# A change to a kernel

A Trainium2 kernel in raw Bass. Each change is traced through the code before it is run; then its result is given, and at the end why.

## The inputs

From the reference program:

~~~python
D_MODEL = 1024
BATCH = 1
SEQ = 1024
DEPTH = 1
MIX_WIDTH = 512
N_BRANCH = 4
MLA_HEADS = 8
QK_NOPE = 64
QK_ROPE = 32
V_HEAD = 64
Q_LORA = 384
KV_LORA = 256
ROPE_THETA = 10000.0
Q_BLOCK = 128
POOL_WINDOWS = (2, 4, 8, 16)
POOL_GROUP = MIX_WIDTH // 4
SSD_HEADS = 8
SSD_HEADDIM = 64
SSD_GROUPS = 2
SSD_STATE = 64
SSD_CHUNK = 128
CONV_WIDTH = 4
SSD_XBC = SSD_HEADS * SSD_HEADDIM + 2 * SSD_GROUPS * SSD_STATE
LRU_BLOCKS = 8
LRU_BLOCK = MIX_WIDTH // LRU_BLOCKS
LRU_C = 8.0
D_FF = 4 * D_MODEL
PLE_DIM = 256
EPS = 1e-6
SPLIT_SIZES = (Q_LORA, KV_LORA, QK_ROPE,
               MIX_WIDTH,
               MIX_WIDTH, SSD_XBC, SSD_HEADS,
               MIX_WIDTH, MIX_WIDTH,
               N_BRANCH * D_MODEL)
IN_COLS = sum(SPLIT_SIZES)
GRID_W = 64
CTX_LEN = 256
CHUNK = 64
GLA_HEADS = 4
GLA_DK = 64
GLA_DV = 128
GLA_GATE_RANK = 16
GLA_GATE_TAU = 16.0
RET_HEADS = 4
RET_DK = 128
RET_DV = 128
RET_GAMMA_EXP0 = 5
ROPE_BASE = 10000.0
N_EXPERTS = 16
EXPERT_FF = 1408
def setup_inputs(seed=0):
    out = dict(first_inputs(seed))
    for name, value in second_inputs(seed + 1).items():
        if name != "x":
            out[name + "_2"] = value
    return out
def setup_inputs(seed=0):
    import zlib
    import numpy as np
    out = dict(_drawn_inputs(seed))
    spreads = {}
    factors = {'q_norm': 8.0,
     'kv_norm': 8.0,
     'ssd_conv_b': 7.222,
     'lru_conv_b': 3.253,
     'lru_b_a': 64.0,
     'lru_b_i': 64.0,
     'g_ple': 7.845,
     'norm1_w_2': 4.745,
     'gla_gate_b_2': 5.283,
     'gla_norm_w_2': 8.0,
     'ret_norm_w_2': 8.0,
     'norm2_w_2': 6.914}
    for name, (base, spread) in spreads.items():
        noise = np.random.default_rng([zlib.crc32(name.encode()), seed]).standard_normal(out[name].shape)
        drawn = base * np.exp(spread * noise) if base else spread * noise
        out[name] = jnp.asarray(drawn.astype(out[name].dtype))
    for name, factor in factors.items():
        out[name] = (out[name] * factor).astype(out[name].dtype)
    return out
~~~

## The kernel

This version passes the check below. Parts that the changes do not touch are left out, as marked.

~~~python
from contextlib import ExitStack
import numpy as np
import concourse.bass as bass
from concourse import mybir
F32 = mybir.dt.float32
F32R = mybir.dt.float32r
I32 = mybir.dt.int32
U32 = mybir.dt.uint32
ALU = mybir.AluOpType
AF = mybir.ActivationFunctionType
AX = mybir.AxisListType
EPS = 1e-6
T = 1024
# ... lines 14 to 36 left out
    def bank(self, b, *event):
        was = self.holder.get(b, ("none",))
        self.holder[b] = event
        return self(*was)
class Sem:
    def __init__(self, count, sem, by):
        self.count, self.sem, self.by, self.n, self.total = count, sem, by, 0, by
    def up(self, *event):
        self.n += self.by
        if event:
            self.count.at[event] = (self.sem, self.n)
        return self.sem, self.by
    @property
    def now(self):
        return self.sem, max(self.n, self.by)
    @property
    def end(self):
        return self.sem, self.total
class Dry:
    def wait_ge(self, sem, value):
        return self
    def then_inc(self, sem, by):
        return self
# ... lines 60 to 90 left out
def program(nc, I, out):
    ctx = ExitStack()
    on = Count()
    sems = {}
    def sem(name, by=1):
        sems[name] = Sem(on, ctx.enter_context(nc.semaphore(name)), by)
        return sems[name]
    def dma_sem(name):
        return sem("dma_" + name, 16)
    base = {}
    def sb(name, n, dt=F32, c=ctx, p=128):
        base[name] = nc.sbuf_base
        return c.enter_context(nc.sbuf_tensor(name, [p, n], dt))[:, :]
    def scratch(name, shape):
        return nc.dram_tensor(name, shape, F32, kind="Internal").ap()
    D_u = scratch("D_u", [22, 128, T])
    D_g = scratch("D_g", [32, 128, T])
    D_y = scratch("D_y", [16, 128, T])
    D_dt = scratch("D_dt", [8, T])
    D_xb = scratch("D_xb", [8, 128, T])
    D_v = scratch("D_v", [29, 128, 1280])
    D_o = scratch("D_o", [8, 128, T])
# ... lines 113 to 118 stand in the diff
    warm = sb("warm", 1)
    bank = [ctx.enter_context(nc.psum_tensor(f"bank{i}", [128, 512], F32))[:, :] for i in range(8)]
    def pr(name, i=0, n=1):
        return par[:, PO[name][0] + i:PO[name][0] + i + n]
    def cn(name, a=0, b=None):
        o, n = CO[name]
        src, o = (con, o) if o < NCON1 else (con2[0], o - NCON1)
        return src[:, o + a:o + (n if b is None else b)]
    ident, ones = cn("ident"), cn("ones")
    def half(h):
        return slice(h * 512, h * 512 + 512)
# ... lines 130 to 134 left out
    WH, WL = sb("WH", 2048, F32R), sb("WL", 2048, F32R)
    WR = sb("WR", 3 * 1024)
    stg = sb("stg", 2048)
    res = sb("res", 8 * T)
    aq2 = sb("aq2", 2 * T)
    acq, ac2 = aq2[:, 0:T], aq2[:, T:2 * T]
    md = sb("md", 96)
    mod = md.rearrange("p (m s) -> p m s", s=2)
    cs_ = sb("cs_", 24)
    cf = sb("cf", 16)
    sb("XH_pad", 8, c=c1)
    XH, XL = sb("XH", 8 * T, F32R, c1), sb("XL", 8 * T, F32R, c1)
    first = on.first = sem("first").sem
    def xc(j):
        return res[:, j * T:(j + 1) * T]
    def xs(size, hi=None, lo=None, off=0):
        hi, lo = (XH, XL) if hi is None else (hi, lo)
        return lambda k, a, b: (hi[:, off + k * size + a:off + k * size + b], lo[:, off + k * size + a:off + k * size + b])
    tiles = [(I["w_in"][m], 8) for m in range(60)]
    tiles += [(I["w_branch"][m], 4) for m in range(32)] + [(I["w_out"][m], 8) for m in range(8)]
# ... lines 155 to 161 stand in the diff
    N_OUT, N_FF, N_PLE, N_OUT2 = 92, 100, 196, N_IN2 + 29
    NT = len(tiles)
    w_raw = [dma_sem(f"w_raw{i}") for i in range(3)]
    w_hi, w_lo, w_used = sem("w_hi"), sem("w_lo"), sem("w_used")
    def w_load(e, n):
        if n >= NT:
            return
        src, K = tiles[n]
        if n >= 3:
            e.wait_ge(*on("w_lo", n - 3))
        e.dma_start(WR[:, n % 3 * 1024:n % 3 * 1024 + K * 128], src).then_inc(*w_raw[n % 3].up("w_raw", n))
    def w_split_hi(e, n):
        if n >= NT:
            return
        m = tiles[n][1] * 128
        raw, hi = WR[:, n % 3 * 1024:n % 3 * 1024 + m], WH[:, n % 2 * 1024:n % 2 * 1024 + m]
        if n >= 2:
            e.wait_ge(*on("w_used", n - 2))
        e.wait_ge(*on("w_raw", n))
        e.activation(hi, raw, AF.Copy).then_inc(*w_hi.up("w_hi", n))
    def w_split_lo(e, n):
# ... lines 183 to 185 left out
        raw, hi = WR[:, n % 3 * 1024:n % 3 * 1024 + m], WH[:, n % 2 * 1024:n % 2 * 1024 + m]
        e.wait_ge(*on("w_hi", n))
        e.tensor_tensor(WL[:, n % 2 * 1024:n % 2 * 1024 + m], raw, hi.bitcast(F32), ALU.subtract).then_inc(
            *w_lo.up("w_lo", n))
    def gemm_steps(e, n, x, a, b, bk, last, at_k=None):
        K, j = tiles[n][1], n % 2 * 1024
        e.wait_ge(*on("w_lo", n))
        for k in range(K):
            whi, wlo = (w[:, j + k * 128:j + k * 128 + 128] for w in (WH, WL))
            xhi, xlo = x(k, a, b)
# ... lines 196 to 202 left out
        mm.then_inc(*w_used.up("gemm", n, a))
        if last:
            on.at["w_used", n] = on.at["gemm", n, a]
    def gemm(*args):
        for _ in gemm_steps(*args):
            pass
# ... lines 209 to 214 left out
    def rstd_act(e, r, D, n, banks, key):
# ... lines 216 to 218 left out
        for h in range(0, n, 512):
            b, m = banks[h // 512], min(512, n - h)
            e.wait_ge(*on(*key, "sum", h // 512))
            e.activation(r[:, h:h + m], bank[b][:, 0:m], AF.Ln, scale=1.0 / D, bias=cn("eps")).then_inc(
                *act_norm.up(*key, "mean", h // 512))
        for h in range(0, n, 512):
            m = min(512, n - h)
            e.wait_ge(*on(*key, "mean", h // 512))
            e.activation(r[:, h:h + m], r[:, h:h + m], AF.Exp, scale=-0.5).then_inc(
                *act_norm.up(*key, "rstd", h // 512))
    pe_norm, act_norm = sem("pe_norm"), sem("act_norm")
    def join(e, stage):
        for name in ("pe_", "act_", "dve_", "pool_", "dma_"):
            for full, s in sems.items():
                if full.startswith(name + stage):
                    e.wait_ge(*s.end)
# ... lines 235 to 274 stand in the diff
                e.wait_ge(*a0_dve.now)
            e.tensor_tensor(acq, acq, sq[:, j % 2 * T:j % 2 * T + T], ALU.add).then_inc(*a0_dve.up("a0.sum", j))
        def low(h, j):
            if j % 2 == 0:
                o = j * T + h * 512
# ... lines 280 to 285 stand in the diff
                xj = xc(j)[:, half(h)]
                e.scalar_tensor_tensor(xj, xj, pr("g_mix", j), r0[:, half(h)], ALU.mult, ALU.mult).then_inc(
                    *a0_dve.up("a0.x", h, j))
                if j:
                    low(h, j - 1)
        e.wait_ge(*on("a0.cf"))
        e.scalar_tensor_tensor(cf, cf, 1.0, pr("cc", 0, 16), ALU.add, ALU.mult).then_inc(*a0_dve.up())
# ... lines 293 to 299 stand in the diff
                o = j * T + h * 512
                e.wait_ge(*on("a0.hi", h, j))
                e.tensor_tensor(XL[:, o:o + 512], xc(j)[:, half(h)], XH[:, o:o + 512].bitcast(F32),
                                ALU.subtract).then_inc(*a0_pool.up("a0.lo", h, j))
    cM = ExitStack()
    cqv = sb("cqv", 6 * T, c=cM)
    ip_act, ip_dve = sem("act_inproj"), sem("dve_inproj")
# ... lines 307 to 310 left out
    def inproj_pe(e):
        for m in range(60):
            for h in range(2):
                e.wait_ge(*on.bank(h, "ip", m, h))
                at_k = (lambda k: e.wait_ge(*on("a0.lo", h, k))) if m == 0 else None
                for _ in gemm_steps(e, m, xs(T), h * 512, h * 512 + 512, h, h == 1, at_k):
                    yield 2 * m + h
                yield 2 * m + h + 1
    def inproj_act(e):
        for m in range(60):
            for h in range(2):
                if h == 0 or m >= 28:
                    e.wait_ge(*on("gemm", m, h * 512))
# ... lines 324 to 330 left out
    def inproj_dve(e):
        for m in range(60):
            for h in range(2):
                if h == 1 and m < 28:
                    e.wait_ge(*on("gemm", m, 512))
# ... lines 336 to 378 left out
    cq = [cqv[:, j * T:(j + 1) * T] for j in range(3)]
    ckv = [cqv[:, j * T:(j + 1) * T] for j in range(3, 5)]
    krdt = cqv[:, 5 * T:6 * T]
    kr = krdt
    q_, k_ = [qk[:, a * T:(a + 1) * T] for a in range(2)], [qk[:, (2 + a) * T:(3 + a) * T] for a in range(2)]
    SEGS = ((cq, 384, "q_norm"), (ckv, 256, "kv_norm"))
    PROJ = ((q_, uq, 384, 3, cq), (k_, ukv, 256, 2, ckv))
# ... lines 386 to 393 stand in the diff
        join(e, "first")
        e.dma_start(posr[0:1, :], I["positions"]).then_inc(*d_mla[2].up("mla.pos_in"))
        e.dma_start(uqr, I["w_uq"][:, 1536:3072]).then_inc(*d_mla[0].up("mla.uqr"))
        e.dma_start(vw, I["w_ukv"][:, 1024:2048]).then_inc(*d_mla[1].up("mla.vw"))
        e.dma_start(uq, I["w_uq"][:, 0:1536]).then_inc(*d_mla[3].up())
        e.dma_start(ukv, I["w_ukv"][:, 0:1024]).then_inc(*d_mla[3].up("mla.uq"))
        st.upto("a0")
        for h in range(2):
            e.wait_ge(*on("ip", 5, h))
        e.dma_start(D_dt, cqv[32:40, 5 * T:6 * T]).then_inc(*d_dt.up("dt_out"))
        for x in ("ang", "q", "kv", "rope", "v"):
            st.upto("mla", x)
        e.wait_ge(*on("dt_out"))
# ... lines 407 to 409 left out
        for i in range(4):
# ... lines 411 to 414 left out
            e.dma_start(D_y[i], yt).then_inc(*d_y[0].up("y", i))
# ... lines 416 to 514 left out
    def attention_act(e, st):
# ... lines 516 to 518 left out
        e.activation(cosT, tB, AF.Sin, scale=0.5).then_inc(*mla_act.up("mla.trig"))
# ... lines 520 to 531 left out
        for tc in range(8):
            e.wait_ge(*on("mla.vp", tc))
            e.activation(vN[:, tc * 512:tc * 512 + 512], bank[B_S[tc % 2][0]][:, :], AF.Copy).then_inc(
# ... lines 535 to 537 left out
        for a in range(2):
            e.activation(k_[a][64:96, :], kr[64:96, :], AF.Copy).then_inc(*mla_act.up())
# ... lines 540 to 596 left out
        V = mla_dve
# ... lines 598 to 667 left out
        V = mla_dve
# ... lines 669 to 685 left out
        V = mla_dve
# ... lines 687 to 703 left out
        e.activation(t1, t1, AF.Exp, scale=-1.0).then_inc(*A.up(*key, "exp"))
# ... lines 705 to 891 left out
        V = ssd_dve
# ... lines 893 to 907 left out
        A = ssd_act
# ... lines 909 to 962 left out
        V = ssd_dve
# ... lines 964 to 1032 left out
        V = ssd_dve
# ... lines 1034 to 1100 left out
    def lru_act_(e, st):
        A = lru_act
        join(e, "ssd")
        e.wait_ge(*d_y[2].end)
        e.wait_ge(*on("lru.lam"))
        log1p_act(e, A, hb[:, 8:12], hb[:, 12:16], ("lru", "lam"))
        for j in range(4):
            st.upto("lru.gate", j)
            for s, dst in enumerate((lt1, lt2)):
                for k in range(2):
# ... lines 1111 to 1113 left out
                    e.activation(dst[:, half(k)], bank[B_S[s][k]][:, :], AF.Tanh, scale=0.5,
                                 bias=hb[:, 4 * s + j:4 * s + j + 1]).then_inc(*A.up("lru.tanh", j, s, k))
            e.wait_ge(*on("lru.la", j))
            e.activation(tj(av, j), lt1, AF.Exp).then_inc(*A.up())
            e.activation(tj(mv, j), lt1, AF.Tanh, scale=-1.0).then_inc(*A.up("lru.am", j))
# ... lines 1119 to 1123 left out
        for j in range(4):
# ... lines 1125 to 1129 left out
            e.activation(lt1, lt1, AF.Tanh, scale=0.7978845608028654).then_inc(*A.up("lru.gt", j))
        st.upto("lru", "end")
    def lru_dve_(e, st):
        V = lru_dve
# ... lines 1134 to 1144 left out
        for j in range(4):
# ... lines 1146 to 1150 left out
            e.wait_ge(*on("lru.tanh", j, 1, 1))
# ... lines 1152 to 1176 left out
    pl_pe, pl_act, pl_dve = sem("pe_pool"), sem("act_pool"), sem("dve_pool")
# ... lines 1178 to 1187 left out
    def pool_first_sp(e):
        e.dma_start(wp, I["w_pool"]).then_inc(*d_pl[2].up("pl.w"))
# ... lines 1190 to 1213 left out
    def pool_act(e, st):
        for g in range(4):
            st.upto("pool", g)
            for k in range(2):
# ... lines 1218 to 1220 left out
                e.activation(tj(yo, g % 2)[:, half(k)], bank[B_S[g % 2][k]][:, :], AF.Copy,
                             scale=pr("pool_scale", g)).then_inc(*pl_act.up("pl.y", g, k))
    def pool_dve(e, st):
        V = pl_dve
        for g in range(4):
# ... lines 1226 to 1240 left out
            e.tensor_tensor(d[:, 16:32], d[:, 16:32], rw[:, 16:32], ALU.subtract).then_inc(*V.up())
            e.scalar_tensor_tensor(d[:, 32:], cur[:, 32:], 1.0 / (2 << g), rw[:, 32:], ALU.mult, ALU.subtract).then_inc(
                *V.up("pl.d", g))
    c2 = ExitStack()
    yr, gr, mrg = sb("yr", 4 * T, c=c2), sb("gr", 3 * T, c=c2), sb("mrg", 8 * T, c=c2)
    c2.close()
    c2 = ExitStack()
    YH, YL = sb("YH", 8 * T, F32R, c2), sb("YL", 8 * T, F32R, c2)
# ... lines 1249 to 1256 stand in the diff
    pl2_act, pl2_dve, pl2_pool = sem("act_ple"), sem("dve_ple"), sem("pool_ple")
    d_gate = [dma_sem(f"gate{i}") for i in range(3)]
# ... lines 1259 to 1265 stand in the diff
        return stg[:, i % 2 * 512:i % 2 * 512 + 512]
    rN = stg[:, T:2 * T]
    def y_ready(e, b):
        for s in ((d_y[0],), d_yp, (d_y[2],), (d_y[3],))[b]:
            e.wait_ge(*s.end)
    def branch_first_sp(e):
        e.wait_ge(*on("lru.y", 3))
# ... lines 1273 to 1275 left out
        for n in range(2):
            e.wait_ge(*on("u", 28 + n))
            e.dma_start(gr[:, n * T:(n + 1) * T], D_g[n]).then_inc(*d_gate[n].up("br.g", n))
    def branch_sp(e):
# ... lines 1280 to 1283 left out
        for n in range(32):
            b, m = divmod(n, 8)
            w_load(e, 60 + n + 3)
# ... lines 1287 to 1294 left out
        for m in range(8):
            for h in range(2):
                if m:
                    e.wait_ge(*on("wo.ev", m - 1, h))
                e.dma_start(ac2[:, half(h)], I["xT"][m][:, half(h)]).then_inc(*d_xin[h].up("wo.x", m, h))
            w_load(e, N_OUT + m + 3)
    def branch_y_sp(e, b, j):
# ... lines 1302 to 1304 left out
        e.dma_start(tj(yr, n % 4), D_y[n]).then_inc(*d_yin[n % 4].up("br.y", n))
    def branch_pe(e):
        for n in range(32):
            b, m = divmod(n, 8)
            off = b % 2 * 4 * T
            for h in range(2):
                bk = (2 * n + h) % 8
                e.wait_ge(*on.bank(bk, "br.ev", n, h))
                gemm(e, 60 + n, xs(T, off=off), h * 512, h * 512 + 512, bk, h == 1,
                     (lambda k: e.wait_ge(*on("br.ylo", 4 * b + k))) if m + h == 0 else None)
        for m in range(8):
            for h in range(2):
                bk = (2 * m + h) % 8
                e.wait_ge(*on.bank(bk, "wo.ev", m, h))
                gemm(e, N_OUT + m, xs(T), h * 512, h * 512 + 512, bk, h == 1,
                     (lambda k: e.wait_ge(*on("wo.lo", h, k))) if m == 0 else None)
    def branch_y_act(e, b, j):
# ... lines 1322 to 1326 left out
        e.activation(XH[:, o:o + T], tj(yr, n % 4), AF.Copy).then_inc(*br_act.up("br.yhi", n))
    def branch_act(e):
# ... lines 1329 to 1338 left out
        for h in range(2):
            for j in range(8):
# ... lines 1341 to 1343 left out
                e.activation(XH[:, o:o + 512], mrg[:, o:o + 512], AF.Copy).then_inc(*br_act.up("wo.hi", h, j))
# ... lines 1345 to 1350 left out
    def next_hi(e, A, key, nxt, gain, m, h):
        o = m * T + h * 512
        e.wait_ge(*on(key + ".res", m, h))
        e.activation(YH[:, o:o + 512], xc(m)[:, half(h)], AF.Copy, scale=pr(gain, m)).then_inc(*A.up(nxt + ".hi", h, m))
    def next_lo(e, V, nxt, gain, m, h):
        o = m * T + h * 512
        e.wait_ge(*on(nxt + ".hi", h, m))
        e.scalar_tensor_tensor(YL[:, o:o + 512], xc(m)[:, half(h)], pr(gain, m), YH[:, o:o + 512].bitcast(F32),
                               ALU.mult, ALU.subtract).then_inc(*V.up(nxt + ".lo", h, m))
    def sum_sq_act(e, A, key, m, h):
        q = 2 * m + h
        e.wait_ge(*on(key + ".res", m, h))
        if m:
            if q >= 6:
                e.wait_ge(*on(key + ".q_free", q - 4))
            e.activation(q_slot(q), xc(m)[:, half(h)], AF.Square).then_inc(*A.up(key + ".sq", m, h))
        else:
            e.activation(acq[:, half(h)], xc(m)[:, half(h)], AF.Square).then_inc(*A.up(key + ".sq", m, h))
    def branch_dve(e):
        V = br_dve
        join(e, "pool")
        join(e, "inproj")
        def y_lo(b, j):
# ... lines 1374 to 1376 left out
            e.tensor_tensor(XL[:, o:o + T], tj(yr, n % 4), XH[:, o:o + T].bitcast(F32), ALU.subtract).then_inc(
# ... lines 1378 to 1380 left out
        for n in range(32):
# ... lines 1382 to 1386 left out
            for h in range(2):
                bk = (2 * n + h) % 8
                dst = mrg[:, m * T + h * 512:m * T + h * 512 + 512]
                e.wait_ge(*on("gemm", 60 + n, h * 512))
                e.wait_ge(*on("br.g", n))
                e.scalar_tensor_tensor(g_[:, half(h)] if b else dst, g_[:, half(h)], 1.0, bank[bk][:, :], ALU.add,
                                       ALU.mult).then_inc(*V.up("br.ev", n, h))
# ... lines 1394 to 1397 left out
        def low(h, j):
            if j % 2 == 0:
                o = j * T + h * 512
                e.wait_ge(*on("wo.hi", h, j))
                e.tensor_tensor(XL[:, o:o + 512], mrg[:, o:o + 512], XH[:, o:o + 512].bitcast(F32),
                                ALU.subtract).then_inc(*V.up("wo.lo", h, j))
# ... lines 1404 to 1406 left out
        for m in range(8):
            for h in range(2):
                e.wait_ge(*on("gemm", N_OUT + m, h * 512))
                e.wait_ge(*on("wo.x", m, h))
                e.scalar_tensor_tensor(xc(m)[:, half(h)], bank[(2 * m + h) % 8][:, :], 0.5, ac2[:, half(h)],
                                       ALU.mult, ALU.add).then_inc(*V.up("wo.ev", m, h))
# ... lines 1413 to 1418 left out
    def sum_sq_dve(e, V, key, m, h, lag=1):
        q = 2 * m + h - lag
        if 2 <= q < 16:
            e.wait_ge(*on(key + ".sq", q // 2, q % 2))
            a = acq[:, half(q % 2)]
            e.tensor_tensor(a, a, q_slot(q), ALU.add).then_inc(*V.up(key + ".q_free", q))
            on.at[key + ".sum",] = on.at[key + ".q_free", q]
    def branch_pool(e):
        for n in range(32):
            w_split_lo(e, 62 + n)
        for h in range(2):
            for j in range(1, 8, 2):
                o = j * T + h * 512
                e.wait_ge(*on("wo.hi", h, j))
                e.tensor_tensor(XL[:, o:o + 512], mrg[:, o:o + 512], XH[:, o:o + 512].bitcast(F32),
                                ALU.subtract).then_inc(*br_pool.up("wo.lo", h, j))
        for m in range(8):
            w_split_lo(e, N_OUT + m + 2)
    def norm_pe(e, key):
        e.wait_ge(*on(key[0] + ".sum"))
        rstd_pe(e, acq, T, (6, 7), (key[1],))
# ... lines 1440 to 1443 left out
    NORM_FF, NORM_PLE = ("wo", "ff"), ("ff", "ple")
# ... lines 1445 to 1457 left out
    def ada_load(e, m, i):
        if m:
            e.wait_ge(*on("ada.ev", m - 1, i))
        e.dma_start((ac2, acq)[i], I["w_ada"][m]).then_inc(*d_ada[i].up("ada", m, i))
    def ff_pe_(e):
        for t, (f, two, m) in enumerate(FF):
            if t == 1:
                for i in range(2):
                    for h in range(2):
                        e.wait_ge(*on("ada.diag", i))
                        e.wait_ge(*on.bank(4 + 2 * i + h, "ada.ev", 47, i))
# ... lines 1469 to 1476 left out
            for h in range(2):
                bk = (2 * t + h) % 4
                e.wait_ge(*on.bank(bk, "ff.ev", t, h))
# ... lines 1480 to 1483 left out
    def ff_act_(e):
        A = ff_act
        rstd_act(e, rN, 1024, T, (6, 7), ("ff",))
        def hi(i):
# ... lines 1488 to 1492 left out
            e.activation(XH[:, o:o + 512], f_slot(i), AF.Copy).then_inc(*A.up("ff.fhi", i))
        for t, (f, two, m) in enumerate(FF):
            for h in range(2):
                if not two:
                    i = f * 8 + 2 * m + h
                    e.wait_ge(*on("ff.ev", t, h))
# ... lines 1499 to 1504 left out
    def ff_dve_(e):
        V = ff_dve
        def lo(i):
# ... lines 1508 to 1510 left out
            e.tensor_tensor(XL[:, o:o + 512], f_slot(i), XH[:, o:o + 512].bitcast(F32), ALU.subtract).then_inc(
                *V.up("ff.flo", i))
        for t, (f, two, m) in enumerate(FF):
# ... lines 1514 to 1532 left out
            for h in range(2):
                if not two:
                    i = f * 8 + 2 * m + h
                    e.wait_ge(*on("gemm", N_FF + t, h * 512))
# ... lines 1537 to 1539 left out
                    e.scalar_tensor_tensor(f_slot(i), bank[(2 * t + h) % 4][:, :], 0.0, rN[:, half(h)], ALU.max,
                                           ALU.mult).then_inc(*V.up("ff.ev", t, h))
# ... lines 1542 to 1545 left out
                else:
                    rs = xc(m)[:, half(h)]
                    e.wait_ge(*on("gemm", N_FF + t, h * 512))
                    e.tensor_tensor(rs, rs, bank[(2 * t + h) % 4][:, :], ALU.add).then_inc(*V.up("ff.ev", t, h))
                    if f == 7:
                        on.at["ff.res", m, h] = V.now
                        sum_sq_dve(e, V, "ff", m, h)
                        next_lo(e, V, "ple", "g_ple", m, h)
        sum_sq_dve(e, V, "ff", 8, 0)
        e.wait_ge(*V.now)
        for q in range(2):
            e.scalar_tensor_tensor(cs_[:, q * 8:q * 8 + 8], mod[:, 8:16, q], 1.0, pr("norm1", 0, 8), ALU.add,
                                   ALU.mult).then_inc(*V.up("cs"))
    def ff_pool_(e):
        for t in range(96):
# ... lines 1561 to 1593 stand in the diff
                if m:
                    if i > 2:
                        e.wait_ge(*on("ple.add", i - 1, 0))
                    e.activation(zs[:, half(0)], xc(m)[:, half(h)], AF.Square).then_inc(*A.up("ple.sq", i, 0))
                    if i > 2:
                        e.wait_ge(*on("ple.add", i - 1, 1))
                    e.activation(zs[:, half(1)], xc(m)[:, half(h)], AF.Square, scale=pr("g_final", m)).then_inc(
                        *A.up("ple.sq", i, 1))
                else:
# ... lines 1603 to 1615 stand in the diff
                    e.wait_ge(*on("ple.sq", i, k))
                    e.tensor_tensor(a[:, half(i % 2)], a[:, half(i % 2)], zs[:, half(k)], ALU.add).then_inc(
                        *V.up("ple.add", i, k))
# ... lines 1619 to 1643 stand in the diff
    con2[0] = sb("con2", NCON - NCON1, c=c1)
    XH2, XL2 = sb("XH2", 8 * S, F32R, cX), sb("XL2", 8 * S, F32R, cX)
    hb_, cx = sb("hb_", 2 * T, c=c2), sb("cx", 8 * 256, c=c2)
    rc_, rr_, gc = sb("rc_", 768, c=c2), sb("rr_", T, c=c2), sb("gc", 8, c=c2)
    c2.close()
    f_pe, f_act, f_dve = sem("pe_fin"), sem("act_fin"), sem("dve_fin")
    d_con2, d_cx = dma_sem("con2"), dma_sem("cx")
    d_v = [dma_sem(f"v_out{i}") for i in range(2)]
    d_xb = [dma_sem(f"xb_out{i}") for i in range(4)]
    in2_at = {}
    i2_act, i2_dve = sem("act_in2"), sem("dve_in2")
# ... lines 1655 to 1671 left out
    def in2_act(e):
        for n, s in IN2_UNITS:
            a, b = SEG[n][s]
            if s != 1:
                e.wait_ge(*on("gemm", N_IN2 + n, a))
                if n >= 2:
                    e.wait_ge(*on("v", order2[n - 2]))
                e.activation(stg2[:, n % 2 * S + a:n % 2 * S + b], bank[in2_bank(n, s)][:, 0:b - a], AF.Copy).then_inc(
# ... lines 1680 to 1683 left out
    def in2_dve(e):
        for n, s in IN2_UNITS:
            a, b = SEG[n][s]
            if s == 1:
                e.wait_ge(*on("gemm", N_IN2 + n, a))
# ... lines 1689 to 1708 left out
    def fin_sp(e, st):
        join(e, "ple")
        e.dma_start(con2[0], I["con"][:, NCON1:]).then_inc(*d_con2.up("con2"))
        e.dma_start(cx, I["ctxT"]).then_inc(*d_cx.up("cx"))
# ... lines 1713 to 1722 left out
    def fin_pe(e, st):
        e.wait_ge(*on("ple.sum"))
# ... lines 1725 to 1739 left out
    def fin_act(e, st):
        A = f_act
# ... lines 1742 to 1744 left out
        for h in range(2):
            e.wait_ge(*on("fin", "sum", h))
            e.activation(acq[:, half(h)], bank[6 + h][:, :], AF.Ln, scale=1.0 / 1024, bias=cn("eps")).then_inc(
# ... lines 1748 to 1751 left out
        for h in range(2):
            e.wait_ge(*on("fin.ln", h))
            e.activation(rr_[:, half(h)], rr_[:, half(h)], AF.Exp, scale=-0.5).then_inc(*A.up("fin.rstd2", h))
        for i in range(16):
# ... lines 1756 to 1758 left out
            e.activation(XH2[:, o:o + 512], hb_[:, i % 4 * 512:i % 4 * 512 + 512], AF.Identity,
                         bias=mod[:, j, 0:1]).then_inc(*A.up("fin.hi", i))
# ... lines 1761 to 1764 left out
            if i in (13, 14):
                e.wait_ge(*on("fin", "mean", i - 13))
                e.activation(acq[:, half(i - 13)], acq[:, half(i - 13)], AF.Exp, scale=-0.5).then_inc(
# ... lines 1768 to 1771 left out
        for j in range(8):
            st.upto("cx", j)
            e.wait_ge(*on("cx.x", j))
            e.activation(XH2[:, j * S + T:j * S + S], cx[:, j * 256:(j + 1) * 256], AF.Copy).then_inc(*A.up("cx.hi", j))
# ... lines 1776 to 1778 left out
        V = f_dve
# ... lines 1780 to 1914 left out
        for c0, n in G10:
# ... lines 1916 to 1921 left out
        for c0, n in G10:
# ... lines 1923 to 2012 left out
        A = gla_act
# ... lines 2014 to 2082 left out
    def gla_dve_(e, st):
        V = gla_dve
        join(e, "fin")
        for rc in range(2):
# ... lines 2087 to 2092 left out
            for d in range(2):
# ... lines 2094 to 2103 left out
                for cc in range(10):
                    lo, hi = cc * 128, cc * 128 + 128
# ... lines 2106 to 2289 left out
        for c0, n in G10:
# ... lines 2291 to 2298 left out
        for c0, n in G10:
# ... lines 2300 to 2348 left out
        A = ret_act
# ... lines 2350 to 2377 left out
    def ret_tables_act(e, h):
# ... lines 2379 to 2384 left out
        for d, pos in enumerate(("posf", "posb")):
            e.activation(Dm[:, 256 + d * 128:384 + d * 128], cn(pos), AF.Exp,
                         scale=lg[:, 4 * d + h:4 * d + h + 1]).then_inc(*ret_act.up("ret.pos", h, d))
# ... lines 2388 to 2391 left out
        for c0, n in G10:
# ... lines 2393 to 2395 left out
    def ret_k_act(e, h):
        keN = rmem[h % 2]["keN"]
        e.wait_ge(*on("ret.lcs"))
        for c0, n in G10:
            e.wait_ge(*on("ret.kT", h, "T", c0))
            b = bank[ret_turn_bank(h, c0)]
            for d in range(2):
# ... lines 2403 to 2406 left out
                else:
                    for i in range(2):
                        e.activation(keN[d][:, (8 + i) * 128:(9 + i) * 128], b[:, i * 128:i * 128 + 128], AF.Identity,
                                     scale=far if i == d else near).then_inc(*ret_act.up("ret.kT", h, "N", c0))
# ... lines 2411 to 2433 left out
        V, M = ret_dve, rmem[h % 2]
# ... lines 2435 to 2443 left out
        V = ret_dve
# ... lines 2445 to 2520 left out
        V, Ss = ret_dve, rmem[h % 2]["Ss"]
# ... lines 2522 to 2543 left out
        V, M = ret_dve, rmem[h % 2]
# ... lines 2545 to 2550 left out
    c1, c2 = ExitStack(), ExitStack()
# ... lines 2552 to 2604 left out
    def out2_pe(e):
# ... lines 2606 to 2609 left out
        for m in range(8):
            for h in range(2):
                bk = (2 * m + h) % 8
# ... lines 2613 to 2652 left out
    def out2_act(e):
        A = o2_act
# ... lines 2655 to 2672 left out
        e.activation(rs8, rs8, AF.Exp, scale=-0.5).then_inc(*A.up("out2.r8"))
# ... lines 2674 to 2676 left out
        for s in range(2):
            if s:
                for j in range(8):
                    e.wait_ge(*on("out2.x", j))
                    e.activation(tj(h2, j), tj(h2, j), AF.Identity, bias=mod[:, 24 + j, 0:1],
                                 scale=cs_[:, 16 + j:17 + j]).then_inc(*A.up("out2.h", j))
# ... lines 2683 to 2691 left out
        V = o2_dve
# ... lines 2693 to 2846 left out
        lo = EL[n % NR]
# ... lines 2848 to 2860 left out
        lo = EL[n % NR]
# ... lines 2862 to 2909 left out
        A = x_act
# ... lines 2911 to 2964 left out
        V = x_dve
# ... lines 2966 to 3128 left out
    on.holder = {}
    on.strict = True
# ... lines 3131 to 3150 left out
def layout(x, **A):
    L = {}
# ... lines 3153 to 3164 left out
    tile = lambda w: np.ascontiguousarray(
        w.reshape(w.shape[0] // 128, 128, w.shape[1] // 128, 128).transpose(2, 1, 0, 3)).reshape(
            w.shape[1] // 128, 128, -1)
    L["w_in"] = tile(w)
    uq = A["w_uq"][0].reshape(384, 8, 96)
    uq = np.concatenate([uq[:, :, :64].reshape(384, 512), uq[:, :, 64:].reshape(384, 256),
                         uq[:, :, 64:][:, :, sw].reshape(384, 256)], 1)
    L["w_uq"] = np.ascontiguousarray(tile(uq).transpose(1, 0, 2)).reshape(128, 8 * 384)
    ukv = A["w_ukv"][0].reshape(256, 8, 128)
    kn = tile(np.ascontiguousarray(ukv[:, :, :64]).reshape(256, 512)).transpose(1, 0, 2).reshape(128, 1024)
    vv = np.ascontiguousarray(ukv[:, :, 64:]).reshape(2, 128, 512).transpose(1, 0, 2).reshape(128, 1024)
    L["w_ukv"] = np.concatenate([kn, vv], 1)
    wl = np.zeros((2, 4, 128, 128), f)
    for s, n in enumerate(("lru_w_a", "lru_w_i")):
        for b in range(8):
            o = (b % 2) * 64
            wl[s, b // 2, o:o + 64, o:o + 64] = A[n][0, b]
    L["w_lru"] = np.ascontiguousarray(wl.reshape(8, 128, 128).transpose(1, 0, 2)).reshape(128, 1024)
    L["w_branch"] = np.concatenate([tile(A["w_branch"][0, b]) for b in range(4)])
    L["w_out"] = tile(A["w_out"][0])
# ... lines 3185 to 3191 stand in the diff
    L["ctxT"] = np.ascontiguousarray(A["ctx_2"][0].T.reshape(8, 128, 256).transpose(1, 0, 2)).reshape(128, 2048)
    w2 = A["w_in_2"][0]
    L["w_in2"] = tile(np.concatenate([w2[:, 1024:1056], np.zeros((1024, 96), f), w2[:, 256:512], w2[:, 512:1024],
                                      w2[:, 0:256], w2[:, 1056:1568], w2[:, 2080:2592], w2[:, 2592:3104],
                                      w2[:, 1568:2080], w2[:, 3104:3616]], 1))
    gw = np.zeros((32, 2, 256), f)
    for d in range(2):
        gw[16 * d:16 * d + 16, d] = A["gla_gate_w_2"][0, d]
    L["gla_gw"] = gw.reshape(32, 512)
    L["w_out2"] = tile(A["w_out_2"][0])
    L["w_router"] = np.ascontiguousarray(A["w_router_2"][0].reshape(8, 128, 16).transpose(1, 0, 2)).reshape(128, 128)
    row = np.broadcast_to(ar(16)[:, None], (16, 64)).reshape(-1).astype(f)
    cl = np.broadcast_to(ar(64)[None], (16, 64)).reshape(-1).astype(f)
    iv = (f(10000.0) ** (-ar(32, dtype=f) / f(32))).astype(f)
    ang = np.concatenate([iv[:, None] * row[None], iv[:, None] * cl[None]], 0).astype(f)
    L["rope2"] = np.stack([np.concatenate([np.cos(ang)] * 2), np.concatenate([-np.sin(ang), np.sin(ang)])]).astype(f)
    def cut(w, widths, K):
        w = w.reshape(16, K, 128, -1)
        out, at = [], 0
        for n in widths:
            out.append(w[:, :, :, at:at + n].transpose(0, 2, 1, 3).reshape(16, 128, K * n))
# ... lines 3213 to 3278 left out
def kernel(**inputs):
# ... lines 3280 to 3283 left out
    L = layout(**{k: _np.asarray(v) for k, v in inputs.items()})
    nc = _bacc.Bacc("TRN2", target_bir_lowering=False, num_devices=1)
    arrays, I = {}, {}
    for name, a in L.items():
        a = _np.ascontiguousarray(a)
        arrays[f"in_{name}_dram"] = a
        I[name] = nc.dram_tensor(f"in_{name}_dram", a.shape, _mybir.dt.from_np(a.dtype), kind="ExternalInput").ap()
# ... lines 3291 to 3294 left out
~~~

## The check

Each version is built for the chip and then run in the instruction-level simulator with its race detector on. The run must end, and the outputs must be finite and agree with the reference within bounds. A version can fail by a data race, a semaphore race, a deadlock, NaN or inf, wrong values, a read of memory that it has not written, or a refusal by the build. The simulator fills memory that was never written with NaN and refuses most reads of bytes that still belong to an earlier tile.

## Change 1, to the kernel above

~~~diff
--- before.py
+++ after.py
@@ -113,6 +113,7 @@
     D_h = scratch("D_h", [T, 1024])
     D_m5 = scratch("D_m5", [1, 1024])
     D_acc = scratch("D_acc", [T, 1024])
+    D_p = scratch("D_p", [8, 128, T])
     par = sb("par", NPAR)
     con = sb("con", NCON1)
     con2 = [None]
@@ -155,7 +156,7 @@
     for f in range(9):
         tiles += [(I["w_ff1"][4 * f + j], 8) for j in range(4)] if f < 8 else []
         tiles += [(I["w_ff2"][8 * (f - 1) + m], 4) for m in range(8)] if f else []
-    tiles += [x_ for m in range(8) for x_ in ((I["w_ple_gate"][m], 8), (I["w_ple"][m], 2))]
+    tiles += [(I["w_ple_gate"][m], 8) for m in range(8)]
     order2 = [7, 9, 10, 11, 1, 3, 4, 0, 8, 2, 5, 6, 12, 13, 14, 17, 18, 21, 22, 15, 16, 19, 20, 23, 24, *range(25, 29)]
     N_IN2 = len(tiles)
     tiles += [(I["w_in2"][m], 8) for m in order2] + [(I["w_out2"][m], 8) for m in range(8)]
@@ -235,40 +236,105 @@
     c0 = ExitStack()
     sq = sb("sq", 2 * T, c=c0)
     r0 = sb("r0", T, c=c0)
+    PH, PL, pT = sb("PH", 2 * T, F32R, c0), sb("PL", 2 * T, F32R, c0), sb("pT", 2 * T, c=c0)
+    WPH, WPL, WPR = sb("WPH", 2048, F32R, c0), sb("WPL", 2048, F32R, c0), sb("WPR", 1024, c=c0)
+    p_slots = sb("p_slots", 4 * 512, c=c0)
     c0.close()
+    p_slot = [*(pT[:, half(i)] for i in range(4)), *(p_slots[:, half(i)] for i in range(4))]
+    d_mla = [dma_sem(f"mla{i}") for i in range(4)]
+    d_dt, d_y = dma_sem("dt_out"), [dma_sem(f"y_out{i}") for i in range(4)]
+    d_p = dma_sem("p_in")
+    d_po, d_wp = d_mla + d_y, d_dt
+    a0_pe = sem("pe_first")
     d_par, d_x = dma_sem("par"), [dma_sem(f"x{i}") for i in range(4)]
     a0_act, a0_dve, a0_pool = sem("act_first"), sem("dve_first"), sem("pool_first")
     def first_sp(e):
         e.dma_start(par, I["par"]).then_inc(*d_par.up())
         e.dma_start(con, I["con"][:, 0:NCON1]).then_inc(*d_par.up("par"))
+        e.dma_start(pT, I["pT"]).then_inc(*d_p.up("pT"))
+        p_load(e, 0)
         for j in range(4):
             e.dma_start(res[:, 2 * j * T:(2 * j + 2) * T].rearrange("p (a t) -> p a t", a=2),
                         I["xT"][2 * j:2 * j + 2].rearrange("a p t -> p a t")).then_inc(*d_x[j].up("x", j))
-        for n in range(3):
+        w_load(e, 0)
+        p_load(e, 1)
+        for n in range(1, 3):
             w_load(e, n)
+        for i in range(16):
+            e.wait_ge(*on("p.ev", i))
+            e.dma_start(D_p[i // 2][:, half(i % 2)], p_slot[i % 8]).then_inc(*d_po[i % 8].up("p.out", i))
+    def p_load(e, q):
+        if q:
+            e.wait_ge(*on("p.wlo", q - 1))
+        e.dma_start(WPR, I["w_ple"][q]).then_inc(*d_wp.up("p.w", q))
+    def p_bank(i):
+        return (i if i < 8 else i + 2) % 8
+    def p_pe(e, q):
+        e.wait_ge(*on("p.wlo", q))
+        e.wait_ge(*on("p.lo", 3))
+        for i in range(8 * q, 8 * q + 8):
+            h, bk = i % 2, p_bank(i)
+            e.wait_ge(*on.bank(bk, "p.ev", i))
+            for k in range(2):
+                o = (i // 2 * 2 + k) * 128
+                whi, wlo = WPH[:, o:o + 128], WPL[:, o:o + 128]
+                xhi, xlo = xs(T, PH, PL)(k, h * 512, h * 512 + 512)
+                e.matmul(bank[bk][:, :], whi, xhi, start=k == 0, stop=False)
+                e.matmul(bank[bk][:, :], whi, xlo, start=False, stop=False)
+                mm = e.matmul(bank[bk][:, :], wlo, xhi, start=False, stop=k == 1)
+            mm.then_inc(*a0_pe.up("p.mm", i))
+    def p_free(e, i):
+        e.wait_ge(*on("p.mm", i))
+        e.wait_ge(*(on("p.out", i - 8) if i >= 8 else on("p.lo", 3)))
+    def p_hi(e, q):
+        e.wait_ge(*on("p.w", q))
+        e.activation(WPH[:, q * T:q * T + T], WPR, AF.Copy).then_inc(*a0_act.up("p.whi", q))
+    def p_lo(e, q):
+        e.wait_ge(*on("p.whi", q))
+        e.tensor_tensor(WPL[:, q * T:q * T + T], WPR, WPH[:, q * T:q * T + T].bitcast(F32), ALU.subtract).then_inc(
+            *a0_pool.up("p.wlo", q))
+    def p_ev_act(e, i):
+        p_free(e, i)
+        e.activation(p_slot[i % 8], bank[p_bank(i)][:, :], AF.Copy).then_inc(*a0_act.up("p.ev", i))
     def first_pe(e):
+        p_pe(e, 0)
         e.wait_ge(*on("par"))
         e.wait_ge(*on("a0.sum", 7))
         rstd_pe(e, acq, T, (0, 1), ("a0",))
+        p_pe(e, 1)
     def first_act(e):
+        e.wait_ge(*on("pT"))
+        for h in range(4):
+            e.activation(PH[:, half(h)], pT[:, half(h)], AF.Copy).then_inc(*a0_act.up("p.hi", h))
+        p_hi(e, 0)
         for j in range(8):
             e.wait_ge(*on("x", j // 2))
             if j > 2:
                 e.wait_ge(*on("a0.sum", j - 2))
             dst = acq if j == 0 else sq[:, j % 2 * T:j % 2 * T + T]
             e.activation(dst, xc(j), AF.Square).then_inc(*a0_act.up("a0.sq", j))
+        p_ev_act(e, 0)
+        p_ev_act(e, 1)
         w_split_hi(e, 0)
-        w_split_hi(e, 1)
         e.wait_ge(*on("par"))
         rstd_act(e, r0, 1024, T, (0, 1), ("a0",))
+        p_hi(e, 1)
         for h in range(2):
             for j in range(8):
                 e.wait_ge(*on("a0.x", h, j))
                 o = j * T + h * 512
                 e.activation(XH[:, o:o + 512], xc(j)[:, half(h)], AF.Copy).then_inc(*a0_act.up("a0.hi", h, j))
+                if h == 0:
+                    p_ev_act(e, 8 + j)
+                if h + j == 0:
+                    w_split_hi(e, 1)
         e.wait_ge(*on("par"))
         e.activation(cf, pr("cc", 0, 16), AF.Tanh, scale=0.5).then_inc(*a0_act.up("a0.cf"))
     def first_dve(e):
+        for h in range(4):
+            e.wait_ge(*on("p.hi", h))
+            e.tensor_tensor(PL[:, half(h)], pT[:, half(h)], PH[:, half(h)].bitcast(F32), ALU.subtract).then_inc(
+                *a0_dve.up("p.lo", h))
         for j in range(1, 8):
             e.wait_ge(*on("a0.sq", j))
             if j > 1:
@@ -280,6 +346,9 @@
                 e.wait_ge(*on("a0.hi", h, j))
                 e.tensor_tensor(XL[:, o:o + 512], xc(j)[:, half(h)], XH[:, o:o + 512].bitcast(F32),
                                 ALU.subtract).then_inc(*a0_dve.up("a0.lo", h, j))
+        for i in range(2, 8):
+            p_free(e, i)
+            e.tensor_copy(p_slot[i], bank[p_bank(i)][:, :]).then_inc(*a0_dve.up("p.ev", i))
         for h in range(2):
             e.wait_ge(*on("a0", "rstd", h))
             for j in range(8):
@@ -293,7 +362,9 @@
         e.wait_ge(*a0_dve.now)
         e.tensor_scalar(cf, cf, 0.5, None, ALU.mult).then_inc(*a0_dve.up("a0.cv"))
     def first_pool(e):
+        p_lo(e, 0)
         w_split_lo(e, 0)
+        p_lo(e, 1)
         w_split_lo(e, 1)
         for h in range(2):
             for j in range(1, 8, 2):
@@ -386,8 +457,6 @@
     UNITS = [(a, qb) for qb in range(8) for a in range(2)]
     UNIT_FILL = (4, 3, 4, 3, 4, 4, 4, 4, 5, 4, 5, 5, 5, 5, 5, 6)
     mla_pe, mla_act, mla_dve = sem("pe_mla"), sem("act_mla"), sem("dve_mla")
-    d_mla = [dma_sem(f"mla{i}") for i in range(4)]
-    d_dt, d_y = dma_sem("dt_out"), [dma_sem(f"y_out{i}") for i in range(4)]
     def spans(n):
         return [(h, h // 512, min(512, n - h)) for h in range(0, n, 512)]
     def attention_sp(e, st):
@@ -1249,8 +1318,7 @@
     c2.close()
     c1.close()
     c2 = ExitStack()
-    PH, PL, pT = sb("PH", 2 * T, F32R, c2), sb("PL", 2 * T, F32R, c2), sb("pT", 2 * T, c=c2)
-    zs = sb("zs", T, c=c2)
+    zs, pw = sb("zs", T, c=c2), sb("pw", 8 * T, c=c2)
     c2.close()
     br_act, br_dve, br_pool = sem("act_branch"), sem("dve_branch"), sem("pool_branch")
     ff_pe, ff_act, ff_dve, ff_pool = sem("pe_ff"), sem("act_ff"), sem("dve_ff"), sem("pool_ff")
@@ -1259,7 +1327,6 @@
     d_yin = [dma_sem(f"y_in{i}") for i in range(4)]
     d_xin = [dma_sem(f"x_in{i}") for i in range(2)]
     d_ada = [dma_sem(f"ada{i}") for i in range(2)]
-    d_p = dma_sem("p_in")
     def q_slot(i):
         return stg[:, i % 4 * 512:i % 4 * 512 + 512]
     def f_slot(i):
@@ -1561,33 +1628,28 @@
             w_split_lo(e, N_FF + t + 2)
     def ple_sp(e):
         join(e, "ff")
-        e.dma_start(pT, I["pT"]).then_inc(*d_p.up("pT"))
-        for t in range(16):
+        for i in range(16):
+            e.wait_ge(*on("p.out", i))
+        for m in range(8):
+            e.dma_start(pw[:, m * T:m * T + T], D_p[m]).then_inc(*(d_yin + d_gate + d_xin)[m].up("ple.pw", m))
+            if m >= 4:
+                w_load(e, N_PLE + m - 1)
+        for t in range(4, 8):
             w_load(e, N_PLE + t + 3)
     def ple_pe(e):
         for m in range(8):
-            for two in range(2):
-                if two and m == 0:
-                    e.wait_ge(*on("ple.plo", 3))
-                for h in range(2):
-                    bk = (4 * m + 2 * two + h) % 8
-                    e.wait_ge(*on.bank(bk, "ple.ev", m, two, h))
-                    gemm(e, N_PLE + 2 * m + two, xs(T, PH, PL) if two else xs(T, YH, YL), h * 512, h * 512 + 512, bk,
-                         h == 1, (lambda k: e.wait_ge(*on("ple.lo", h, k))) if m == 0 and not two else None)
-                    if m + two + h == 0:
-                        norm_pe(e, NORM_PLE)
+            for h in range(2):
+                bk = (2 * m + h) % 6
+                e.wait_ge(*on.bank(bk, "ple.ev", m, h))
+                gemm(e, N_PLE + m, xs(T, YH, YL), h * 512, h * 512 + 512, bk, h == 1,
+                     (lambda k: e.wait_ge(*on("ple.lo", h, k))) if m == 0 else None)
+                if m + h == 0:
+                    norm_pe(e, NORM_PLE)
     def ple_act(e):
         A = pl2_act
         rstd_act(e, rN, 1024, T, (6, 7), ("ple",))
         join(e, "ff")
-        e.wait_ge(*on("pT"))
-        for h in range(4):
-            e.activation(PH[:, half(h)], pT[:, half(h)], AF.Copy).then_inc(*A.up("ple.phi", h))
-        for m in range(8):
-            for h in range(2):
-                e.wait_ge(*on("ple.ev", m, 0, h))
-                e.activation(q_slot(h), q_slot(h), AF.Tanh, scale=0.5).then_inc(*A.up("ple.tanh", m, h))
-            w_split_hi(e, N_PLE + 2 * m + 2)
+        def squares(m):
             for h in range(2):
                 i = 2 * m + h
                 e.wait_ge(*on("ple.res", m, h))
@@ -1603,13 +1665,14 @@
                     e.activation(acq[:, half(h)], xc(m)[:, half(h)], AF.Square).then_inc(*A.up("ple.sq", i, 0))
                     e.activation(ac2[:, half(h)], xc(m)[:, half(h)], AF.Square, scale=pr("g_final", m)).then_inc(
                         *A.up("ple.sq", i, 1))
-            w_split_hi(e, N_PLE + 2 * m + 3)
+        for m in range(8):
+            for h in range(2):
+                e.wait_ge(*on("ple.ev", m, h))
+                e.activation(q_slot(h), q_slot(h), AF.Tanh, scale=0.5).then_inc(*A.up("ple.tanh", m, h))
+            w_split_hi(e, N_PLE + m + 2)
+            squares(m)
     def ple_dve(e):
         V = pl2_dve
-        for h in range(4):
-            e.wait_ge(*on("ple.phi", h))
-            e.tensor_tensor(PL[:, half(h)], pT[:, half(h)], PH[:, half(h)].bitcast(F32), ALU.subtract).then_inc(
-                *V.up("ple.plo", h))
         def add(i):
             if i >= 2:
                 for k, a in enumerate((acq, ac2)):
@@ -1619,25 +1682,24 @@
         for m in range(8):
             for h in range(2):
                 q = q_slot(h)
-                e.wait_ge(*on("gemm", N_PLE + 2 * m, h * 512))
+                e.wait_ge(*on("gemm", N_PLE + m, h * 512))
                 e.wait_ge(*on("ple", "rstd", h))
                 if m:
                     e.wait_ge(*on("ple.res", m - 1, h))
-                e.tensor_tensor(q, bank[(4 * m + h) % 8][:, :], rN[:, half(h)], ALU.mult).then_inc(
-                    *V.up("ple.ev", m, 0, h))
+                e.tensor_tensor(q, bank[(2 * m + h) % 6][:, :], rN[:, half(h)], ALU.mult).then_inc(*V.up("ple.ev", m, h))
             for h in range(2):
                 q, rs = q_slot(h), xc(m)[:, half(h)]
                 e.wait_ge(*on("ple.tanh", m, h))
-                e.wait_ge(*on("gemm", N_PLE + 2 * m + 1, h * 512))
-                e.scalar_tensor_tensor(q, q, 1.0, bank[(4 * m + 2 + h) % 8][:, :], ALU.add, ALU.mult).then_inc(
-                    *V.up("ple.ev", m, 1, h))
+                e.wait_ge(*on("ple.pw", m))
+                e.scalar_tensor_tensor(q, q, 1.0, pw[:, m * T + h * 512:m * T + h * 512 + 512], ALU.add, ALU.mult).then_inc(
+                    *V.up())
                 e.wait_ge(*V.now)
                 e.scalar_tensor_tensor(rs, q, 0.5, rs, ALU.mult, ALU.add).then_inc(*V.up("ple.res", m, h))
                 add(2 * m + h - 1)
         add(15)
         on.at["ple.sum",] = V.now
     def ple_pool(e):
-        for t in range(16):
+        for t in range(8):
             w_split_lo(e, N_PLE + t + 2)
     c1, cX, c2 = ExitStack(), ExitStack(), ExitStack()
     stg2 = sb("stg2", 2 * S, c=c1)
@@ -3185,7 +3247,7 @@
     L["w_ff1"] = tile(A["w_ff1"][0])
     L["w_ff2"] = np.concatenate([tile(A["w_ff2"][0, q * 512:(q + 1) * 512]) for q in range(8)])
     L["w_ple_gate"] = tile(A["w_ple_gate"][0])
-    L["w_ple"] = tile(A["w_ple"][0])
+    L["w_ple"] = np.ascontiguousarray(tile(A["w_ple"][0]).reshape(2, 4, 128, 256).transpose(0, 2, 1, 3)).reshape(2, 128, 1024)
     L["pT"] = np.ascontiguousarray(A["p"][0, 0].T.reshape(2, 128, 1024).transpose(1, 0, 2)).reshape(128, 2048)
     L["w_ada"] = np.ascontiguousarray(A["w_ada_2"][0].T.reshape(48, 128, 1024))
     L["fnorm"] = np.ascontiguousarray(A["final_norm_w_2"][None])
~~~

### Trace

1. Diff in order.
 - New DRAM `D_p` [8,128,T].
 - `tiles` loses the eight `w_ple` entries, so `N_IN2 = N_PLE + 8`.
 - Group `c0` gains PH, PL, pT, WPH, WPL (2T each), WPR (T) and p_slots (2T). `d_mla`, `d_dt`, `d_y`, `d_p` are created earlier, and `d_po = d_mla + d_y`, `d_wp = d_dt`. `pe_first` is new.
 - `first_*` gain the PLE projection on banks 0-7, stored to `D_p`.
 - The later `d_mla`/`d_dt`/`d_y` and `d_p` definitions go.
 - The PLE-phase buffers become zs and pw (8T).
 - `ple_*` do only gate gemms, on banks (2m+h)%6. pw is loaded from `D_p`.
 - `w_ple` is laid out as [2,128,1024].

2. Space. c0 is now 2+1+2+2+2+2+2+1+2 = 16T floats, 65536 bytes. The passing code already puts YH and YL, 8T each, after the c1 buffers XH and XL, also 65536 bytes. If the stack base there is the same, the peak is unchanged. zs and pw take 9T after c1 closes, over XH and the start of XL, and end below YH.

3. Layout of `w_ple`. tile gives (8,128,256). Reshape (2,4,128,256) and transpose give, per q, four 256-wide blocks. `o = (i // 2 * 2 + k) * 128`: i=0 gives 0 and 128; i=8 gives 1024 and 1152, the start of q=1; i=15, k=1 gives 1920. `WPH[:, q*T:...]` matches.

4. Banks. i=0..7 use banks 0..7; i=8 uses (10)%8=2, 13 uses 7, 14 uses 0, 15 uses 1. The second half waits by `on.bank`: i=8 on p.ev 2, and so on. rstd_pe takes banks 0 and 1; its bank lines are left out. ACT runs p_ev 0 and 1 before `rstd_act`, so that order can proceed. inproj m=0 takes banks 0 and 1 after p.ev 14 and 15. Each group is six matmuls, start only on the first, with the increment on the last.

5. Can the start phase lock?
 - ACT: p.hi 0-3, p.whi 0, squares, p_ev 0 and 1, w_hi 0, rstd, p.whi 1, a0.hi(0,0), p_ev 8, w_hi 1.
 - Pool: p.wlo 0, w_lo 0, p.wlo 1, w_lo 1.
 - PE: p_pe(0), rstd_pe, p_pe(1).
 - DVE: p.lo, sums, p.ev 2..7, then a0.x.
 - SP: p_load(1) needs only p.wlo 0. p_ev 8 needs p.mm 8 (needing p.wlo 1 and p.ev 2) and p.out 0; neither depends on ACT beyond that point. p.ev 14 needs p.out 6, which needs p.ev 6 on DVE, issued before its rstd wait. No cycle appears.

6. Do early slot writes destroy pT? Slots 0..3 are its halves. `p_free` waits p.lo 3 for i<8, and p.lo 3 follows p.hi 3, so both readers are finished. For i=8..15 it waits p.out(i-8). WPR is reloaded only after p.wlo 0, which follows p.whi 0. These close.

7. PLE phase.
 - Weight loads: m=4..7 issue N_PLE+3..6, then t=4..7 issue +7..10, which reaches N_IN2+2. hi and lo splits reach +9, which is N_IN2+1, the same hand-over as before.
 - w_load(N_PLE+6) waits w_lo N_PLE+3, whose hi split precedes squares(1) but follows squares(0). squares(0) needs pw 0, already issued. No lock.
 - Square i=2m+1 waits add(2m), which DVE issues after ple.res(m,1). It proceeds.
 - q slots: `ple.res(m-1,h)` precedes the overwrite. Gate banks 0-5 are disjoint from norm banks 6 and 7.
 - `ple.pw` is waited before pw is read, and D_p is read after all sixteen `p.out` waits.
 - scalar_tensor_tensor now has both inputs in SBUF, both at partition 0, so the quadrant rule from the Trainium skill's VectorE page is kept.

8. Shared semaphores. d_mla[2] counts p.out 2 (16), p.out 10 (32), pos_in (48). A wait at 48 needs all three, so it cannot be met early. d_dt: p.w 0 (16), p.w 1 (32), dt_out (48); p.w 1 is observed through p.whi 1. `.end` totals count the additions. p.out(i) and p.out(i+8) on one semaphore are separated by `p_free`. Except for p.out 13 on d_y[1], the late ple_sp waits come after higher counts.

9. Who frees the slots after the second round? p.out 8..15 read pT and p_slots from SBUF. Their only printed waits are in ple_sp: `p_free` covers p.out 0..7 only. c0 is closed, and cqv starts at its base: 6T over sq, r0, PH and the first T of PL. pT lies at 7T-9T and p_slots at 14T-16T, under whatever follows cqv.

10. What starts that next phase? attention_sp begins `join(e, "first")`, then loads posr, uqr, vw, uq, ukv. The join matches names beginning pe_first, act_first, dve_first, pool_first or dma_first. The stores are on dma_mla0-3 and dma_y_out0-3, which do not match. act_first's end proves p.ev 15 wrote its slot, not that the store read it. That both DMAs are issued from SP does not make them complete in order: the Trainium skill's DMA page says completion is not FIFO per issuing engine and that nothing orders DMAs across the 16 engines.

11. Could other waits cover it? A wait on uqr (d_mla[0] at 48) implies p.out 8, and similarly for p.out 9-11, so compute that waits for those loads may be safe over pT. The loads themselves wait for nothing of the kind. p.out 12..15 sit on d_y, which those loads do not raise. The visible attention buffers are large: cqv 6T, qk 4T, uqr 1.5T, vw 1T, uq 1.5T and ukv 1T make 15T, and vN is 4096 wide. A region after cqv holding these reaches into 14T-16T unless overlays avoid it. The allocation lines are left out, so the exact buffer on the slots cannot be named.

12. Weighing. Arithmetic, counts, banks and weight hand-over hold. The open point is the reads by p.out 8..15 against reuse of c0 memory, with no completion wait between them. It would be met early as a data race between a store's SBUF read and a load or compute write of attention. A pass remains possible if the unseen layout avoids both slot ranges or its writers wait indirectly. The forecast is a data race.

Verdict before the run: it fails with a data race (chance of passing: 42 in 100).

### Result

The version passed the check. It also gave the right result on a Trainium2 chip.

## Why change 1 passed

A near version failed with a semaphore race:

~~~text
SemaphoreRace: DVE (I-27819) waits for semaphore $173 dma_y_in0 >= 80, which can be met by SP (I-32163) (incremented it to 80) and also by SP (I-32167) (incremented it to 96): on hardware the wait may pass after either.
~~~

From that version to this one:

~~~diff
--- before.py
+++ after.py
@@ -1632,5 +1632,5 @@
             e.wait_ge(*on("p.out", i))
         for m in range(8):
-            e.dma_start(pw[:, m * T:m * T + T], D_p[m]).then_inc(*d_yin[m % 4].up("ple.pw", m))
+            e.dma_start(pw[:, m * T:m * T + T], D_p[m]).then_inc(*(d_yin + d_gate + d_xin)[m].up("ple.pw", m))
             if m >= 4:
                 w_load(e, N_PLE + m - 1)
~~~

The easiest place to break is the reload of `pw`. SP issues eight loads of `D_p[m]`, with no wait on the earlier ones before the later ones, while DVE waits on `ple.pw` for each m in turn.

The line that keeps this right is `.then_inc(*(d_yin + d_gate + d_xin)[m].up("ple.pw", m))`. The three lists hold 4 + 3 + 2 = 9 semaphores, so m = 0..7 take eight different ones. Each DVE wait can then be met only by its own load.

The near version used `d_yin[m % 4]`. The sixteen `br.y` loads over four semaphores leave `dma_y_in0` at 64. Its m = 0 load brings 80 and its m = 4 load 96, and nothing orders the two. That matches the message's `dma_y_in0 >= 80`, met by SP I-32163 (to 80) or I-32167 (to 96): the counts are those of the m = 0 and m = 4 loads, and the instruction numbers are four apart, as those loads are.

The Trainium skill's DMA page gives the rule: DMAs may complete out of issue order, and two in flight on one semaphore can fill each other's count, so each in-flight slot needs its own. The message shows the same here: either load can fill the count that the wait names.

In the first phase, `p_free` waits for `p.out` i-8, so the first store on each shared semaphore has landed before the second is issued.

The trace in hindsight. Steps 11 and 12 went wrong, and so did one sentence of step 9: the waits in `ple_sp` are not the only printed ones that cover the second-round stores, since `y_ready` and `lru_act_` wait for the `.end` of `d_y` semaphores, which count some of them too. Step 11 put the attention buffers in one region after `cqv` and said that it held 14T-16T "unless overlays avoid it". Its 15T was a sum of sizes; no printed line gives those addresses. Step 12 then forecast a data race from an overlap that was never shown. The race detector found none. Whether placement, a wait or, against a later load's write, the order within a DMA ring protects the slots does not appear in the printed lines. That `join(e, "first")` skips `dma_mla` and `dma_y_out` is true, but it does not show a conflict.

Step 7 closed the riskiest access with "`ple.pw` is waited before pw is read". It did not ask which semaphore carries the wait or which other load could fill it. Indexing the nine-entry list for m = 0..7 shows eight distinct semaphores. Step 8 counted only the semaphores that the first phase shares with attention, and skipped `d_yin`, `d_gate` and `d_xin`.

To carry over. When a change issues several DMAs without waits between them and a consumer waits for each in turn, index the semaphore list by hand and check that no two loads in flight share one. Forecast an overlap race only after printed lines place both buffers on the same bytes.
